# A change to a kernel

A Trainium2 kernel in Tile. Each change is traced through the code before it is run; then its result is given, and at the end why.

## The inputs

From the reference program:

~~~python
D_MODEL = 1024
BATCH = 1
SEQ = 512
DEPTH = 1
HEAD_DIM = 64
GRID_W = 64
NA_HEADS = 8
NA_WIN_ROWS = 8
NA_WIN_COLS = 16
NA_QCOL_BLOCK = 16
NA_KCOL_BLOCK = NA_QCOL_BLOCK + NA_WIN_COLS
DIL_CONFIGS = ((128, 1), (512, 4), (2048, 16))
DIL_HEADS_PER_GROUP = 4
DIL_N_GROUPS = len(DIL_CONFIGS)
DIL_QBLOCK = 64
ROT_DIM = HEAD_DIM // 4
ROPE_THETA = 500000.0
NA_WIDTH = NA_HEADS * HEAD_DIM
DIL_WIDTH = DIL_N_GROUPS * DIL_HEADS_PER_GROUP * HEAD_DIM
DIL_OUT_WIDTH = DIL_HEADS_PER_GROUP * HEAD_DIM
IN_WIDTH = 3 * NA_WIDTH + 3 * DIL_WIDTH + 2 * D_MODEL
PEER_HEADS = 8
PEER_NKEYS = 128
PEER_NEXPERTS = PEER_NKEYS * PEER_NKEYS
PEER_QDIM = 256
PEER_TOPK = 16
PEER_CHUNK = 256
PLE_DIM = 256
RMS_EPS = 1e-6
DEPTH_2 = 2
CHUNK = 64
N_EVEN = (DEPTH_2 + 1) // 2
N_ODD = DEPTH_2 // 2
DIFF_HEADS = 4
DIFF_HEAD_DIM = 64
DIFF_V_DIM = 2 * DIFF_HEAD_DIM
DIFF_WIDTH = DIFF_HEADS * DIFF_V_DIM
Q_BLOCK = 128
POOL_WINDOWS = (2, 4, 8, 16)
POOL_GROUPS = len(POOL_WINDOWS)
def setup_inputs(seed=0):
    out = dict(first_inputs(seed))
    for name, value in second_inputs(seed + 1).items():
        if name != "x":
            out[name + "_2"] = value
    return out
def setup_inputs(seed=0):
    import zlib
    import numpy as np
    out = dict(_drawn_inputs(seed))
    spreads = {}
    factors = {'qk_norm_dil': 2.931,
     'norm_ple': 3.419,
     'norm_final_2': 8.08,
     'ab_lambda_2': 3.387,
     'ab_subln_2': 5.201,
     'gla_b_gk_2': 3.288,
     'gla_norm_2': 27.522,
     'norm_ffn_2': 3.887}
    for name, (base, spread) in spreads.items():
        noise = np.random.default_rng([zlib.crc32(name.encode()), seed]).standard_normal(out[name].shape)
        drawn = base * np.exp(spread * noise) if base else spread * noise
        out[name] = jnp.asarray(drawn.astype(out[name].dtype))
    for name, factor in factors.items():
        out[name] = (out[name] * factor).astype(out[name].dtype)
    return out
~~~

## The kernel

This version passes the check below. Parts that the changes do not touch are left out, as marked.

~~~python
import itertools
import math
from contextlib import ExitStack
import numpy as np
import concourse.bass as bass
import concourse.tile as tile
from concourse import mybir
F32 = mybir.dt.float32
F32R = mybir.dt.float32r
F16 = mybir.dt.float16
I32 = mybir.dt.int32
U32 = mybir.dt.uint32
AF = mybir.ActivationFunctionType
OP = mybir.AluOpType
AX = mybir.AxisListType
PSUM = bass.MemoryType.PSUM
D = 1024
T = 512
EPS = 1e-6
SUMS, SPREAD = 21, 24
NA_TICKS, D_TICKS = (2,), (1, 1, 2)
AB_ORDER = [(w[0], int(w[1])) for w in "q0 k0 q1 k1 q2 k2 q3 k3 v0 v1 v2 v3 u3 u2 u1 u0".split()]
AB_OUT = [(w[0], int(w[1])) for w in "a0 a1 a2 a3 b3 b2 b1 b0".split()]
NEG = -1.0e30
SP = 128
ND = T - SP
class Net:
    def __init__(self, tc, ctx, a, units):
        self.tc, self.nc, self.a = tc, tc.nc, a
        P = lambda name, bufs, **k: ctx.enter_context(tc.tile_pool(name=name, bufs=bufs, **k))
        self.cpool = P("const", 1)
        self.wraw = P("wraw", 4)
        self.wsp = P("wsp", 3)
        self.hp = P("hp", 16)
        self.xp = P("xp", 8)
        self.st = P("st", 8)
        self.ps = P("ps", 1, space=PSUM)
        ctx.enter_context(tc.manual_schedule())
        self.n_names = 0
        self.units = units
        self.loaded = self.hi_to = self.lo_to = self.taken = 0
        self.raw, self.hl = {}, {}
        self.hi_eng, self.lo_eng = "act", "dve"
        self.chains, self.launchers = [], []
        self.n_mm = 6
        self.width = T
        self.mm_done, self.timed, self.pend = 0, [], None
    def nm(self, s="t"):
        self.n_names += 1
        return f"{s}{self.n_names}"
    def psum(self, tag, shape=(128, 512)):
        bufs = {"mm": 2, "s": 2, "pt": 2, "o": 1, "n": 1}[tag]
        return self.ps.tile(list(shape), F32, tag=tag, bufs=bufs, name=self.nm(tag))
    def slot(self, s="t", dt=F32):
        return self.slots.tile([128, 512], dt, tag="slot", name=self.nm(s))
    def pairs(self, n, s):
        return [(self.slot(s, F32R), self.slot(s, F32R)) for _ in range(n)]
    def small(self, n, s="s"):
        return self.st.tile([128, n], F32, tag=f"small{n}", name=self.nm(s))
    def const(self, name, shape, dt=F32):
        return self.cpool.tile(list(shape), dt, tag=name, name=name)
    def load_const(self, name, eng):
        src = self.a[name]
        t = self.const("c_" + name, src.shape)
        eng.dma_start(t, src)
        return t
    def _load(self, eng=None):
        i = self.loaded
        if i < len(self.units):
            t = self.wraw.tile([128, 1024], F32, tag="raw", name=self.nm("raw"))[:, 0:self.units[i].shape[-1]]
            (eng or self.nc.sync).dma_start(t, self.units[i])
            self.raw[i] = t
        self.loaded += 1
    def _hi(self):
        i = self.hi_to
        if i < len(self.units):
            h = self.wsp.tile([128, 1024], F32R, tag="wh", name=self.nm("wh"), bufs=4)[:, 0:self.raw[i].shape[-1]]
            self.round_hi(h, self.raw[i], self.hi_eng)
            self.hl[i] = h
        self.hi_to += 1
    def _lo(self):
        i = self.lo_to
        if i < len(self.units):
            r, h = self.raw.pop(i), self.hl[i]
            l = self.wsp.tile([128, 1024], F32R, tag="wl", name=self.nm("wl"))[:, 0:r.shape[-1]]
            eng = self.nc.gpsimd if self.lo_eng == "pool" else self.nc.vector
            eng.tensor_tensor(l, r, h.bitcast(F32), OP.subtract)
            self.hl[i] = (h, l)
        self.lo_to += 1
    def round_hi(self, h, x, eng="act"):
        if eng == "act":
            self.nc.scalar.activation(h, x, AF.Copy)
        else:
            self.nc.vector.tensor_copy(h, x)
    def take(self):
        i = self.taken
        while self.lo_to <= i + 2:
            while self.hi_to <= self.lo_to:
                self._hi()
            self._lo()
        while self.hi_to <= i + 3:
            self._hi()
        while self.loaded <= i + 6:
            self._load()
        self.taken += 1
        return self.hl.pop(i)
    def later(self, f, n=1):
        def gen():
            yield n
            f()
        self.spawn(gen())
    def hilo(self, x, hi, lo, eng="act", lag=False):
        self.round_hi(hi, x, eng)
        f = lambda: self.nc.vector.tensor_tensor(lo, x, hi.bitcast(F32), OP.subtract)
        self.later(f) if lag else f()
    def act_tile(self):
        return self.hp.tile([128, 1024], F32R, tag="a", name=self.nm("a"))
    def halves(self, t):
        b = t.bitcast(F16)
        return b[:, 0:1024], b[:, 1024:2048]
    def act_tiles(self, n):
        t = [self.act_tile() for _ in range(n)]
        return [(v[:, 0:512], v[:, 512:1024]) for v in t]
    def spawn(self, gen):
        self.chains.append([0, gen])
        self._step(self.chains[-1])
    def _step(self, ch):
        try:
            ch[0] = next(ch[1]) or 1
        except StopIteration:
            ch[0] = None
    def tick(self):
        for ch in list(self.chains) + self.launchers[:1]:
            ch[0] -= 1
            if ch[0] <= 0:
                self._step(ch)
        self.chains = [c for c in self.chains if c[0] is not None]
        self.launchers = [c for c in self.launchers if c[0] is not None]
    def drain(self):
        while self.chains or self.launchers:
            self.tick()
    def wait_for(self, d, i):
        def get():
            while i not in d:
                self.tick()
            return d[i]
        return get
    def launch(self, units, make, ticks):
        def gen():
            for u, n in zip(units, itertools.cycle(ticks)):
                self.spawn(make(u))
                if n:
                    yield n
        self.launchers.append([1, gen()])
    def mm3(self, ps, wh, wl, act, cols):
        K = len(act)
        for k in range(K):
            ah, al = act[k]() if callable(act[k]) else act[k]
            w = cols(wh, k)
            self.nc.tensor.matmul(ps, w, ah, start=(k == 0), stop=False)
            self.nc.tensor.matmul(ps, w, al, start=False, stop=False)
            self.nc.tensor.matmul(ps, cols(wl, k), ah, start=False, stop=(k == K - 1))
            self.counted()
    def counted(self, n=3):
        self.n_mm += n
        self.mm_done += n
        while self.timed and self.timed[0][0] <= self.mm_done:
            self.timed.pop(0)[1]()
        if self.n_mm >= 12:
            self.n_mm -= 12
            self.tick()
    def at(self, n, f):
        self.timed.append((self.mm_done + n, f))
        self.timed.sort(key=lambda e: e[0])
    def linear(self, act, n_tiles, evac):
        K = len(act)
        per = 1024 // (128 * K)
        c = 0
        while c < n_tiles:
            wh, wl = self.take()
            for s in range(min(per, n_tiles - c)):
                ps = self.psum("o" if self.pend == [] else "mm")[:, 0:self.width]
                self.mm3(ps, wh, wl, act,
                         lambda w, k: w[:, (k * per + s) * 128:(k * per + s + 1) * 128])
                if self.pend is None:
                    evac(c, ps)
                else:
                    self.pend.append((evac, c, ps))
                c += 1
    def norm_begin(self, gain):
        self.gain = gain
        self.g_act = self.act_tiles(8)
        self.ss = self.cpool.tile([128, 512], F32, tag="ss", name=self.nm("ss"))
        self.lows = []
# ... lines 195 to 199 left out
        def lo():
            nc.vector.scalar_tensor_tensor(l, x, g, h.bitcast(F32), OP.mult, OP.subtract)
# ... lines 202 to 215 left out
    def norm_sums(self):
        ps = self.psum("n")
        for i in range(4):
            self.nc.tensor.matmul(ps[:, i:i + 1], self.ss[:, i * 128:(i + 1) * 128], self.ones[:, 0:1], start=True, stop=True)
        self.rtok = self.keep(4, "rtok")
        self.rsqrt(self.rtok, ps[:, 0:4], 1.0 / D)
        return self.expand(self.rtok)
    def norm_spread(self, e):
        self.rstd = self.cpool.tile([128, 512], F32, tag="rstd", name=self.nm("rstd"))
        self.nc.scalar.activation(self.rstd, self.spread_ps(e), AF.Copy)
    def norm_start(self, hook=None, sums=SUMS, spread=SPREAD):
        def first():
            e = self.norm_sums()
            self.at(spread, lambda: second(e))
        def second(e):
            self.norm_spread(e)
            pend, self.pend = self.pend, None
            if hook is not None:
                hook()
            for evac, c, ps in pend:
                evac(c, ps)
        self.pend = []
        self.at(sums, first)
    def expand(self, r):
        e = self.slot("sp")
        self.nc.vector.tensor_copy(e.rearrange("p (i n) -> p i n", i=4), r[:, :, None].to_broadcast([128, 4, 128]))
        return e
    def spread_ps(self, e):
        ps = self.psum("n")
        for i in range(4):
            self.nc.tensor.transpose(ps[:, i * 128:(i + 1) * 128], e[:, i * 128:(i + 1) * 128], self.ident)
        return ps
    def rsqrt(self, out, x, scale, eps=EPS):
        self.rsqrt_b(out, *self.rsqrt_a(x, scale, eps))
    def rsqrt_a(self, x, scale, eps=EPS):
        nc = self.nc
        n = x.shape[-1]
        v, y = self.small(n), self.small(n)
        nc.vector.tensor_scalar(v, x, scale, eps, OP.mult, OP.add)
        nc.scalar.activation(y, v, AF.Sqrt)
        return v, y
    def rsqrt_b(self, out, v, y):
        nc = self.nc
        nc.vector.reciprocal(y, y)
        nc.vector.tensor_tensor(v, v, y, OP.mult)
        nc.vector.tensor_tensor(v, v, y, OP.mult)
        nc.vector.tensor_scalar(v, v, -0.5, 1.5, OP.mult, OP.add)
        nc.vector.tensor_tensor(out, y, v, OP.mult)
    def keep(self, n, s):
        return self.cpool.tile([128, n], F32, tag=s, name=self.nm(s))
    def setup(self):
        nc = self.nc
        self.gains = self.load_const("gains", self.nc.sync)
        self.x = [self.xp.tile([128, 512], F32, tag="x", name=self.nm("x")) for c in range(8)]
        io = self.cpool.tile([128, 512], F32, tag="ss", name="io")[:, 0:128]
# ... lines 271 to 281 left out
    def tok_major(self, ps, out=lambda t: t, in_=lambda t: t):
        t = self.slot("t")
        self.nc.scalar.activation(out(t), in_(ps), AF.Copy)
        yield 2
        pt = self.psum("pt")
        for j in range(4):
            self.nc.tensor.transpose(pt[:, j * 128:(j + 1) * 128], t[:, j * 128:(j + 1) * 128], self.ident)
        return pt
    def v_tok(self, ps, r, dst, out=lambda t: t, in_=lambda t: t):
        def chain():
            pt = yield from self.tok_major(ps, out, in_)
            v = dst()
            self.nc.vector.tensor_tensor(v.rearrange("p (i d) -> p i d", i=4), pt.rearrange("p (i d) -> p i d", i=4),
                                         r()[:, :, None].to_broadcast([128, 4, 128]), OP.mult)
        self.spawn(chain())
    def row_sums(self, ps, cols, sq, start=True, stop=True):
        for i in range(4):
            self.nc.tensor.matmul(ps[:, cols[i]:cols[i] + 1], sq[:, i * 128:(i + 1) * 128], self.ones[:, 0:1],
                                  start=start, stop=stop)
    def mix1(self, ctx):
        nc = self.nc
        self.slots = ctx.enter_context(self.tc.tile_pool(name="slot1", bufs=35))
        gp = ctx.enter_context(self.tc.tile_pool(name="gp1", bufs=2))
        slot, pairs = self.slot, self.pairs
        t2x = lambda s: self.xp.tile([128, 512], F32, tag="x", name=self.nm(s))
# ... lines 307 to 317 left out
        def squares():
            s2 = [self.ss, slot("ss2")]
            for c in range(8):
                sq = s2[c] if c < 2 else slot("sq")
                nc.scalar.activation(sq, self.x[c], AF.Square)
                if c >= 2:
                    nc.vector.tensor_tensor(s2[c % 2], s2[c % 2], sq, OP.add)
                if c == 1:
                    yield 1
            nc.vector.tensor_tensor(self.ss, self.ss, s2[1], OP.add)
# ... lines 328 to 333 left out
        def tables():
            yield 8
            R = rope.rearrange("p (o i d) -> p o i d", o=2, i=4)
            G = fg.rearrange("p (g d) -> p g d", g=3)
# ... lines 338 to 352 left out
        O = {"nat": (nat_out, nat_out), "na": (na_out, na_in), "res": (res_out, res_in)}
# ... lines 354 to 374 left out
        def qk_group(n, gi, order, table, dst):
            sums = gp.tile([128, n * 8], F32, tag="sums", name=self.nm("sums"))
            toks = {}
            orders = [order(c) for c in range(n)]
            def first(c, ps):
                pt = yield from self.tok_major(ps, *O[orders[c]])
                sq, x = slot("sq"), slot("xt")
                nc.scalar.activation(x, pt, AF.Copy)
                nc.scalar.activation(sq, pt, AF.Square)
                nc.vector.tensor_reduce(sums[:, c * 8:(c + 1) * 8], sq.rearrange("p (i d) -> p i d", d=64), AX.X, OP.add)
                toks[c] = x
                if c == n - 1:
                    self.spawn(factors())
# ... lines 388 to 403 left out
            def last(c):
# ... lines 405 to 407 left out
                if table is not None:
                    T_ = rt[:, table(c)]
# ... lines 410 to 426 left out
        def v_unit(order, dst):
            return lambda c, ps: self.v_tok(ps, lambda: rtok[order(c)], lambda: dst.setdefault(c, slot("V")), *O[order(c)])
# ... lines 429 to 434 left out
            def evac(c, ps):
                def chain():
                    t = slot("t")
                    out, in_ = O[order]
                    nc.scalar.activation(out(t), in_(ps), AF.Copy)
                    for d, off, n, r in ((dst, 0, 4, order), (dst2, 64, 3, order + "+")):
                        yield 2
                        pt = self.psum("pt")
                        for j in range(n):
                            nc.tensor.transpose(pt[:, j * 128:(j + 1) * 128], t[:, off + j * 128:off + (j + 1) * 128], self.ident)
                        d[c] = slot("V")
                        v3 = lambda x: x[:, 0:n * 128].rearrange("p (i d) -> p i d", i=n)
                        nc.vector.tensor_tensor(v3(d[c]), v3(pt), rtok[r][:, 0:n, None].to_broadcast([128, n, 128]), OP.mult)
                self.spawn(chain())
# ... lines 449 to 454 left out
        def scores(parts, bias, m):
            ps = [self.psum("s") for _ in range(2)]
            n = 256 // len(parts)
            for i, (q, k) in enumerate(parts):
                for hh in range(2):
                    nc.tensor.matmul(ps[hh][:, i * n:(i + 1) * n], q[half(hh)], k[half(hh)], start=True, stop=True)
            s = slot("S")
            for hh in range(2):
                nc.vector.scalar_tensor_tensor(s[:, hh * 256:(hh + 1) * 256], ps[hh][:, 0:256], 0.125, bias[hh], OP.mult, OP.add)
            nc.vector.tensor_reduce(m, s.rearrange("p (h n) -> p h n", h=2), AX.X, OP.max, negate=True)
            return s
        def unit(first, last, ready=lambda u: True):
            def make(u):
# ... lines 468 to 481 left out
                P = slot("PT")
# ... lines 483 to 493 left out
        def accumulate(key, j, parts):
            if key not in acc:
                acc[key] = self.psum("o")
            for i, (v, P) in enumerate(parts):
                for hh in range(2):
                    nc.tensor.matmul(acc[key][half(hh), j * 128:(j + 1) * 128], v[:, half(hh)], P[hh],
                                     start=(i == 0), stop=(i == len(parts) - 1))
            return acc.pop(key) if j == 3 else None
        def window(V, V2, j):
            v, b = (V2, j - 1) if j in (1, 2) else (V, 2 * (j // 3))
            return tile_of(v, b), tile_of(v, b + 1)
        def na_bias(h):
            if h < 8 and h not in bias_t:
                b = slot("bias"), slot("bias")
                nc.sync.dma_start(b[0], self.a["nab"][h][:, 0:512])
                nc.sync.dma_start(b[1][:, 0:256], self.a["nab"][h][:, 512:768])
                bias_t[h] = (b[0][:, 0:256], b[1][:, 0:256], b[1][:, 0:256], b[0][:, 256:512])
        def na_first(u):
            hp, j = u
            for h in range(2 * hp, 2 * hp + 4):
                na_bias(h)
            m = self.small(2)
            s = scores([(tile_of(qn[hp], j), kn[hp][:, k0[j]:k0[j] + 256])], [bias_t[2 * hp + hh][j] for hh in range(2)], m)
            return s, m, self.small(2)
        def na_last(u, P):
            hp, j = u
            o = accumulate(hp, j, list(zip(window(VN[hp], VO[hp], j), P)))
            if o is not None:
                hi, lo = o_na[hp] = self.act_tiles(1)[0]
                v = lambda t: t.rearrange("p (r c) -> p c r", r=8)
                src = o.rearrange("p (c r) -> p c r", r=8)
                nc.scalar.activation(v(hi), src, AF.Copy)
                nc.vector.tensor_tensor(v(lo), src, v(hi.bitcast(F32)), OP.subtract)
        def launch_na():
            while len(kn) < 4:
                yield 1
            self.launch([(hp, j) for hp in range(4) for j in range(4)],
                        unit(na_first, na_last, lambda u: u[0] in VO), NA_TICKS)
        self.spawn(launch_na())
        self.linear(act, 4, v_window(VN, VO, "na"))
        o_kind = {}
        def d_first(u):
            hp, kind, i = u
            if kind == 0:
                parts = [(tile_of(qd[hp], i), kd[hp][:, k0[i]:k0[i] + 256])]
            else:
                parts = [(tile_of(qd[g * 2 + hp], i), tile_of(kd[g * 2 + hp], i)) for g in (1, 2)]
            m = nmax[:, kind, hp, :, i]
            s = scores(parts, [mB if kind else bias_d[i]] * 2, m)
            return s, m, zsum[:, kind, hp, :, i]
        def d_last(u, P):
            hp, kind, i = u
            v = (tile_of(VD[2 + hp], i), tile_of(VD[4 + hp], i)) if kind else window(VD[hp], VDO[hp], i)
            o = accumulate(("d", hp, kind), i, list(zip(v, P)))
            if o is not None:
                t = o_kind[hp, kind] = slot("o")
                if kind == 0:
                    nc.scalar.activation(t, o, AF.Copy)
                else:
                    nc.scalar.activation(t.rearrange("p (m r) -> p r m", r=4), o.rearrange("p (r m) -> p r m", r=4), AF.Copy)
                    self.spawn(merge(hp))
        def merge(hp):
            o0, o1 = o_kind.pop((hp, 0)), o_kind.pop((hp, 1))
            L = stat[:, 80 + 16 * hp:96 + 16 * hp]
# ... lines 558 to 562 left out
            for k in range(2):
                e = slot("e")
                nc.vector.tensor_copy(e.rearrange("p (i h d) -> p i h d", i=4, h=2),
                                      L4[:, k].rearrange("p h i -> p i h")[:, :, :, None].to_broadcast([128, 4, 2, 64]))
                es.append(e)
            nc.gpsimd.tensor_tensor(o0, o0, o1, OP.subtract)
            yield 1
            w = slot("w")
# ... lines 571 to 589 left out
        order = lambda c: "res" if c >= 2 else "nat"
        self.linear(act, 6, qk_group(6, 2, order, lambda c: 0 if c >= 2 else 2, qd))
        self.linear(act, 6, qk_group(6, 3, order, lambda c: 1 if c >= 2 else 3, kd))
        def launch_d():
            while len(kd) < 6:
                yield 1
            self.launch([(hp, k, i) for hp in range(2) for k in range(2) for i in range(4)],
                        unit(d_first, d_last, lambda u: (4 + u[0] in VD if u[1] else u[0] in VDO)), D_TICKS)
        self.spawn(launch_d())
        self.linear(act, 2, v_window(VD, VDO, "nat"))
        self.linear(act, 4, lambda c, ps: v_unit(lambda c: "res", VD)(2 + c, ps))
        gate = {}
        def evac_gate(c, ps):
            g = slot("g")
            nc.vector.tensor_tensor(g, ps, self.rstd, OP.mult)
            nc.scalar.activation(g, g, AF.Tanh, scale=0.5)
            gate[c] = g
        self.linear(act, 16, evac_gate)
        w_na, w_dil = ([self.wait_for(o, i) for i in range(n)] for o, n in ((o_na, 4), (o_dil, 2)))
        mg = []
        def evac_na(c, ps):
            nc.vector.scalar_tensor_tensor(gate[c], gate[c], 1.0, ps, OP.add, OP.mult)
        def evac_dil(c, ps):
            g, g2 = gate[c], gate[c + 8]
            nc.vector.scalar_tensor_tensor(g2, g2, 1.0, ps, OP.add, OP.mult)
            nc.vector.tensor_tensor(g, g, g2, OP.add)
            mg.extend(self.act_tiles(1))
            if c < 7:
                self.hilo(g, *mg[c], lag=True)
            else:
                self.hilo(g, *mg[c], eng="dve")
# ... lines 621 to 629 left out
    def peer(self, ctx):
        nc = self.nc
        fix = ctx.enter_context(self.tc.tile_pool(name="fix2", bufs=1))
        big = ctx.enter_context(self.tc.tile_pool(name="big2", bufs=2))
        dram = ctx.enter_context(self.tc.tile_pool(name="dram2", bufs=1, space=bass.MemoryType.DRAM))
        u_ctx = ExitStack()
        self.slots = u_ctx.enter_context(self.tc.tile_pool(name="slot2", bufs=19))
# ... lines 637 to 639 left out
        fixed = lambda name, n, dt=F32: fix.tile([128, n], dt, tag=name, name=name)
# ... lines 641 to 643 left out
        nc.scalar.dma_start(keys[:, 0:256], self.a["keys"])
        nc.gpsimd.iota(iota2, pattern=[[1, 128], [0, 2]], base=0, channel_multiplier=0, allow_small_or_imprecise_dtypes=True)
        nc.gpsimd.iota(io16, pattern=[[1, 16]], base=0, channel_multiplier=0, allow_small_or_imprecise_dtypes=True)
        hh = []
        def parts(t):
            return t[:, 0:ND], t[:, ND:2 * ND]
        def true_h():
            yield 4
            ts = []
            for c in range(8):
                hh.append(parts(self.act_tile()))
                t = slot("th")
                nc.vector.scalar_tensor_tensor(t, self.x[c], self.gain[:, c:c + 1], self.rstd, OP.mult, OP.mult)
                self.hilo(t[:, SP:], *hh[c], lag=True)
                ts.append(t)
                yield 2
                if c % 4 == 3:
                    pt = self.psum("pt")
                    for j in range(4):
                        nc.tensor.transpose(pt[:, j * 128:(j + 1) * 128], ts[j][:, 0:SP], self.ident)
                    nc.scalar.activation(h_tok[:, (c - 3) * 128:(c + 1) * 128], pt, AF.Copy)
                    ts = []
        VI = [slot("VI") for _ in range(4)]
        U = [v.bitcast(U32) for v in VI]
        v_at = lambda i, half, h: i_at(VI, i, half, h)
        def i_at(t, i, half, h, base=0):
            b = base + half * 128 + h * 16
            return t[i][:, b:b + 16]
        done = []
        def top16(it):
            for v, ix, s, r in it:
                nc.vector.max(v[:, 0:8], s)
            for v, ix, s, r in it:
                nc.vector.max_index(ix[:, 0:8], v[:, 0:8], s)
            for v, ix, s, r in it:
                nc.vector.match_replace(r, v[:, 0:8], s, -3.0e38)
            for v, ix, s, r in it:
                nc.vector.max(v[:, 8:16], r)
            for v, ix, s, r in it:
                nc.vector.max_index(ix[:, 8:16], v[:, 8:16], r)
        def query(c, ps):
            h, half = divmod(c, 2)
            def chain():
                q = slot("q")
                nc.scalar.activation(q, ps, AF.Copy)
                yield 2
                pq = self.psum("pt")
                for i in range(4):
                    nc.tensor.matmul(pq[:, i * 128:(i + 1) * 128], q[:, i * 128:(i + 1) * 128],
                                     keys[:, half * 128:half * 128 + 128], start=True, stop=True)
                sc = slot("sc")
                nc.scalar.activation(sc, pq, AF.Copy)
                yield 1
                s2 = slot("sc2")
                for i0 in (0, 2):
                    it = []
                    for i in (i0, i0 + 1):
                        it.append((i_at(VI, i, half, h), i_at(U, i, half, h, 256), sc[:, i * 128:(i + 1) * 128],
                                   s2[:, i * 128:(i + 1) * 128]))
                    top16(it)
                    if i0 == 0:
                        yield 1
                done.append(c)
            self.spawn(chain())
        sel = {}
        def select(i):
# ... lines 710 to 714 left out
            SC, PO = sp[:, 0:128].rearrange("p (h s) -> p h s", h=8), sp.bitcast(U32)[:, 128:256].rearrange("p (h s) -> p h s", h=8)
# ... lines 716 to 736 left out
            P = sp.bitcast(I32)[:, 128:256]
# ... lines 738 to 759 left out
            for half in range(2):
                tab = fi[:, half * 128:(half + 1) * 128].rearrange("p (h a) -> p h a", h=8)
                for hp in range(4):
# ... lines 763 to 766 left out
                    e4 = e.rearrange("p (h s a) -> p h s a", h=2, s=16)
                    nc.gpsimd.tensor_tensor(e4, e4, tab[:, 2 * hp:2 * hp + 2, None, :].to_broadcast([128, 2, 16, 16]), OP.mult)
                    todo.append((half, hp, e3))
                    if len(todo) > 2:
                        hf, h2, e_ = todo.pop(0)
                        nc.vector.tensor_reduce(idx[:, hf * 128 + h2 * 32:hf * 128 + h2 * 32 + 32], e_, AX.X, OP.add)
# ... lines 773 to 780 left out
            pt = self.psum("pt")
            for k, t in enumerate((idx[:, 0:128], idx[:, 128:256], g)):
                nc.tensor.transpose(pt[:, k * 128:(k + 1) * 128], t, self.ident)
            o = slot("idxT").bitcast(F16)
            nc.scalar.activation(o[:, 0:256], pt[:, 0:256], AF.Copy)
            nc.scalar.activation(o[:, 256:384], pt[:, 256:384], AF.Copy, scale=2.0 ** 14)
            nc.vector.scalar_tensor_tensor(o[:, 384:512], pt[:, 256:384], 2.0 ** 14, o[:, 256:384], OP.mult, OP.subtract)
            sel[i] = o
        TB = 24
        Gd = dram.tile([ND // TB, 128, 128, TB], F32, name="Gd")
        ad = dram.tile([128, 128, ND], F32, name="ad")
        def g_products(st, t0, o1, parts, block):
            yield 1
            for b in range(2):
                pg = self.psum("s")
                for k in range(4):
                    for n, r in enumerate(parts):
                        nc.tensor.matmul(pg[:, k * 128:(k + 1) * 128], o1[:, 2 * b + k // 2, :, k % 2], r[:, 2 * b + k // 2, :, k % 2],
                                         start=(n == 0), stop=(n == 1))
                nc.scalar.activation(st[:, :, t0 + 4 * b:t0 + 4 * b + 4].rearrange("p i t -> p t i"),
                                     pg.rearrange("p (t i) -> p t i", t=4), AF.Copy, scale=2.0 ** -14)
                yield 1
            if block is not None:
                nc.scalar.dma_start(Gd[block], st)
        st = {}
        def build_g(i):
            o = sel.pop(i)
            it = iota2.rearrange("p (i t) -> p i t", t=2)[:, None].to_broadcast([128, 4, 128, 2])
            for t in range(0, 128, 8):
                block, t0 = divmod((i - 1) * 128 + t, TB)
                if t0 == 0:
                    st[block] = big.tile([128, 128, TB], F32, tag="big", name=self.nm("st"))
                room = [v for _ in range(2) for v in self.halves(self.act_tile())]
                o1, r1, r2, o2 = (v.rearrange("p (b i t) -> p b i t", b=4, t=2) for v in room)
                col = lambda j: o[:, j * 128 + t:j * 128 + t + 8].rearrange("p (b t) -> p b t", b=4)[
                    :, :, None, :].to_broadcast([128, 4, 128, 2])
                nc.vector.tensor_tensor(o1, it, col(0), OP.is_equal)
                nc.vector.tensor_tensor(o2, it, col(1), OP.is_equal)
                yield 2
                for j, r in enumerate((r1, r2)):
                    nc.vector.tensor_tensor(r, o2, col(2 + j), OP.mult)
                self.spawn(g_products(st[block], t0, o1, (r1, r2), block if t0 == TB - 8 else None))
                yield 1 + (t // 8) % 2
        self.pace = 3
        def routing():
            while len(done) < 16:
                yield 1
            yield from select(0)
            self.spawn(fetched())
            yield from select(1)
            for i in range(1, 4):
                nxt = select(i + 1) if i < 3 else None
                for n, w in enumerate(build_g(i)):
                    if nxt is not None and n % 2 == 0:
                        if next(nxt, "end") == "end":
                            nxt = None
                    yield w
                if nxt is not None:
                    yield from nxt
            yield 3
            self.pace = 1
            yield from load_g(0)
            yield 2
            self.spawn(prepare(0))
            yield from load_g(1)
        gather = {"tile": lambda: self.hp.tile([128, D], F32, tag="a", name=self.nm("row"))}
        y_done = []
        PACES = itertools.cycle((2, 2, 1, 2, 1))
        def fetched():
            jobs = [(m, k) for m in "uv" for k in range(128)]
            rows = {}
            def fetch(n):
                if n < len(jobs):
                    m, k = jobs[n]
                    rows[n] = gather["tile"]()
                    nc.gpsimd.indirect_dma_start(rows[n], None, self.a["rows_" + m],
                                                 bass.IndirectOffsetOnAxis(ap=at[:, k:k + 1], axis=0))
            for n in range(3):
                fetch(n)
            for n, (m, k) in enumerate(jobs):
                yield self.pace or next(PACES)
                r = rows.pop(n)
                if m == "u":
                    nc.vector.scalar_tensor_tensor(r, r, 1.0, h_tok, OP.mult, OP.mult, accum_out=a_tok[:, k:k + 1])
                elif k == 0:
                    nc.vector.tensor_scalar(y_tok, r, w_tok[:, 0:1], None, OP.mult)
                else:
                    nc.vector.scalar_tensor_tensor(y_tok, r, w_tok[:, k:k + 1], y_tok, OP.mult, OP.add)
                fetch(n + 3)
                if m == "u" and k % 32 == 31:
                    b = slice(k - 31, k + 1)
                    nc.scalar.activation(a_tok[:, b], a_tok[:, b], AF.Gelu)
                    nc.vector.tensor_tensor(w_tok[:, b], w_tok[:, b], a_tok[:, b], OP.mult)
            for b in range(2):
                yield 1
                pt = self.psum("pt")
                for j in range(4):
                    c = 4 * b + j
                    nc.tensor.transpose(pt[:, j * 128:(j + 1) * 128], y_tok[:, c * 128:(c + 1) * 128], self.ident)
                for j in range(4):
                    x = self.x[4 * b + j][:, 0:SP]
                    nc.vector.tensor_tensor(x, pt[:, j * 128:(j + 1) * 128], x, OP.add)
            y_done.append(1)
        self.norm_start(lambda: self.spawn(true_h()))
        self.linear(act, 16, query)
        while len(hh) < 8:
            self.tick()
        C, G, ready = {}, {}, {g: 0 for g in range(16)}
        def load_g(g):
            G[g] = big.tile([128, ND // TB, 8 * TB], F32, tag="big", name=self.nm("G"))
            for q in range(0, ND // TB, 4):
                nc.sync.dma_start(G[g][:, q:q + 4, :].rearrange("p b (i t) -> p b i t", t=TB),
                                  Gd[q:q + 4, :, g * 8:(g + 1) * 8, :].rearrange("b p i t -> p b i t"))
                yield 2
        def prepare(g):
            if g:
                C[g] = [parts(self.act_tile()) for _ in range(8)]
            else:
                C[g] = [tuple(v[:, 0:ND] for v in p) for p in pairs(8, "C")]
            gt = G.pop(g)
            src = {}
            def fetch(k):
                if k < 8:
                    src[k] = self.slot("ar")[:, 0:ND]
                    nc.sync.dma_start(src[k], ad[g * 8 + k])
            def split(k, a):
                self.round_hi(C[g][k][0], a)
                yield 1
                nc.vector.tensor_tensor(C[g][k][1], a, C[g][k][0].bitcast(F32), OP.subtract)
                ready[g] += 1
            def split_later(k, a):
                yield 1
                yield from split(k, a)
            fetch(0)
            fetch(1)
            for k in range(8):
                fetch(k + 2)
                yield 2 if k % 3 else 1
                a = src.pop(k)
                v = a.rearrange("p (b t) -> p b t", t=TB)
                nc.gpsimd.tensor_tensor(v, v, gt[:, :, k * TB:(k + 1) * TB], OP.mult)
                self.spawn(split_later(k, a))
        self.spawn(routing())
        self.width = ND
        def gelu(c, ps):
            a = slot("a")[:, 0:ND]
            nc.scalar.activation(a, ps, AF.Gelu)
            nc.scalar.dma_start(ad[c], a)
        def until(f):
            while not f():
                self.tick()
        for c in range(128):
            self.linear(hh, 1, lambda _, ps, c=c: gelu(c, ps))
        self.pace = None
        for g in range(16):
            last = g == 15
            until(lambda: ready[g] == 8)
            if g == 1:
                u_ctx.close()
                self.slots = ctx.enter_context(self.tc.tile_pool(name="slot3", bufs=7))
                rows = ctx.enter_context(self.tc.tile_pool(name="rows3", bufs=6))
                wide = lambda dt=F32: rows.tile([128, D], dt, tag="row", name=self.nm("row"))
                gather["tile"] = wide
            def evac(c, ps):
                x = self.x[c][:, SP:]
                nc.vector.tensor_tensor(x, ps, x, OP.add)
                if last:
                    if c == 0:
                        self.norm_begin(self.gains[:, 16:24])
                    self.norm_chunk(c)
            if not last:
                self.spawn(prepare(g + 1))
                if g < 14:
                    self.spawn(load_g(g + 2))
            else:
                until(lambda: y_done)
                pp = []
                for k in range(2):
                    p = h_tok[:, k * 512:(k + 1) * 512]
                    nc.scalar.dma_start(p, self.a["p"][k])
                    t = wide(F32R)
                    pp.append((t[:, 0:512], t[:, 512:1024]))
                    self.hilo(p, *pp[k])
            for c in range(8):
                self.linear_one(C[g], c, evac)
            C.pop(g)
        self.width = T
        t = [y_tok, h_tok, wide(), wide()]
        self.ple(pp, [v[:, k * 512:(k + 1) * 512] for v in t for k in range(2)])
    def linear_one(self, act, c, evac):
        self.linear(act, 1, lambda _, ps: evac(c, ps))
    def peer_units(self):
        a = self.a
        return [a[n][i] for n, k in (("peer_w_query", 16), ("peer_u", 128), ("peer_v", 128)) for i in range(k)]
    def ple(self, pp, pw):
        nc = self.nc
        slot = self.slot
        act = self.g_act
        def evac_p(c, ps):
            nc.scalar.activation(pw[c], ps, AF.Copy)
        self.at(SUMS, lambda: self.at(SPREAD, lambda e=self.norm_sums(): self.norm_spread(e)))
        self.linear(pp, 8, evac_p)
        def evac(c, ps):
            t, x = slot("t"), self.x[c]
            nc.vector.tensor_tensor(t, ps, self.rstd, OP.mult)
            nc.scalar.activation(t, t, AF.Tanh, scale=0.5)
            nc.vector.scalar_tensor_tensor(t, t, 1.0, pw[c], OP.add, OP.mult)
            nc.vector.scalar_tensor_tensor(x, t, 0.5, x, OP.mult, OP.add)
            if c == 0:
                self.norm_begin(self.gains[:, 24:32])
            self.norm_chunk(c)
        self.linear(act, 8, evac)
    def mix2(self, ctx):
        nc = self.nc
        self.slots = ctx.enter_context(self.tc.tile_pool(name="slot4", bufs=36))
# ... lines 996 to 999 left out
        for dst, name in ((lamv, "lambda"), (mdiag, "mdiag"), (sub, "subln"), (psc, "pool_scale"), (inv, "inv")):
            nc.gpsimd.dma_start(dst, self.a[name])
        pw = slot("pw")
        nc.gpsimd.dma_start(pw, self.a["pool_w"])
        lt = slot("lt")
        nlam = self.keep(1, "nlam")
        def lam():
            l4 = lamv.rearrange("p (k d) -> p k d", k=4)
            nc.vector.tensor_tensor(lt[:, 0:128].rearrange("p (k d) -> p k d", k=2), l4[:, 0:4:2], l4[:, 1:4:2], OP.mult)
            e = self.small(2)
            nc.vector.tensor_reduce(e, lt[:, 0:128].rearrange("p (k d) -> p k d", k=2), AX.X, OP.add)
            nc.scalar.activation(e, e, AF.Exp)
            nc.vector.tensor_tensor(nlam, e[:, 1:2], e[:, 0:1], OP.subtract)
            nc.vector.tensor_scalar(nlam, nlam, -0.2, None, OP.add)
        q, k, V, acc = {}, {}, {}, {}
        out_a, out_b = {}, {}
        def scaled(dst, c, ps):
            t = slot("qk")
            if dst is q:
                nc.vector.scalar_tensor_tensor(t, ps, 0.125, self.rstd, OP.mult, OP.mult)
            else:
                nc.vector.tensor_tensor(t, ps, self.rstd, OP.mult)
            dst[c] = t
        def pool(g, ps):
# ... lines 1024 to 1026 left out
            def chain():
                s, sh = u, 1
                while sh < w:
                    yield 1
                    n = slot("ws")
                    nc.gpsimd.tensor_copy(n[:, 0:sh], s[:, 0:sh])
                    nc.gpsimd.tensor_tensor(n[:, sh:512], s[:, sh:512], s[:, 0:512 - sh], OP.add)
                    s, sh = n, sh * 2
                yield 1
# ... lines 1036 to 1045 left out
                nc.vector.scalar_tensor_tensor(l, p2, psc[:, g:g + 1], h.bitcast(F32), OP.mult, OP.subtract)
            self.spawn(chain())
        def attend(u):
            h, i = u
            n = (i + 1) * 128
            S, z = [], []
            for m in range(2):
# ... lines 1053 to 1059 left out
                nc.scalar.activation(s[:, :n], ps[:, :n], AF.Exp, bias=mx, accum_out=zz)
                S.append(s[:, :n])
                z.append(zz)
            yield 1
            nc.vector.reciprocal(z[1], z[1])
# ... lines 1065 to 1072 left out
            PT = slot("PT")
            nc.scalar.activation(PT[:, :n], pt[:, :n], AF.Copy)
            yield 1
            while h not in V:
                yield 1
            if h not in acc:
                acc[h] = self.psum("o")
            for j in range(i + 1):
# ... lines 1081 to 1084 left out
            o, sq = slot("o"), slot("sq")
            src = acc.pop(h)
            nc.scalar.activation(sq, src, AF.Square)
            nc.scalar.activation(o, src, AF.Copy)
            yield 1
            pn = self.psum("n")
# ... lines 1091 to 1099 left out
        def attention():
            for h in range(4):
                while h not in k:
                    yield 1
                for i in range(4):
                    self.spawn(attend((h, i)))
                    yield 1
        self.norm_start()
        self.spawn(attention())
        v_unit = lambda c, ps: self.v_tok(ps, lambda: self.rtok, lambda: V.setdefault(c, slot("V")))
# ... lines 1110 to 1116 left out
    def gla_early(self):
        nc = self.nc
        w = self.slot("wk")
        nc.gpsimd.dma_start(w[:, 0:128], self.a["w_gk"])
        self.wk = self.const("wk", (128, 256), F32R)
        def split():
            yield 20
            x = w[:, 0:128].rearrange("p (k n) -> p k n", n=16)
            v = self.wk.rearrange("p (k w n) -> p w k n", w=2, n=16)
            nc.scalar.activation(v[:, 0], x, AF.Copy)
            nc.vector.tensor_tensor(v[:, 1], x, v[:, 0].bitcast(F32), OP.subtract)
        self.spawn(split())
    def ffn(self, ctx, gain, name, out=None):
        nc = self.nc
        self.slots = ctx.enter_context(self.tc.tile_pool(name=name, bufs=36))
        slot = self.slot
        act = self.g_act
        hid = {}
        def up(g):
            hid[g] = self.act_tiles(8) if g % 2 == 0 else self.pairs(8, "hid")
            def evac(c, ps):
                t = slot("t")
                nc.vector.scalar_tensor_tensor(t, ps, 0.0, self.rstd, OP.max, OP.mult)
                nc.scalar.activation(t, t, AF.Square)
                if c < 7:
                    self.hilo(t, *hid[g][c], lag=True)
                else:
                    self.hilo(t, *hid[g][c])
            self.linear(act, 8, evac)
        def down(g):
            if g == 3:
                self.residual(hid[g], gain, last=gain is None)
            else:
                self.linear(hid[g], 8, lambda c, ps: nc.vector.tensor_tensor(self.x[c], ps, self.x[c], OP.add))
            del hid[g]
# ... lines 1152 to 1164 left out
    def ffn_units(self, i):
        w1, w2 = self.a[f"ffn_w1_{i}"], self.a[f"ffn_w2_{i}"]
        up = lambda g: [w1[g * 8 + c] for c in range(8)]
        down = lambda g: [w2[g * 8 + c] for c in range(8)]
        return up(0) + up(1) + down(0) + up(2) + down(1) + up(3) + down(2) + down(3)
    def gla(self, ctx):
        nc = self.nc
        self.slots = ctx.enter_context(self.tc.tile_pool(name="slot6", bufs=37))
# ... lines 1173 to 1175 left out
        up, b_gk, gn = c1[0:32, 0:512], self.keep(4, "b_gk"), self.keep(8, "gn")
# ... lines 1177 to 1189 left out
        ps = self.psum("o")
# ... lines 1191 to 1196 left out
        def evac_low(_, ps):
            nc.vector.tensor_tensor(low[0:32], ps[0:32], self.rstd[0:32], OP.mult)
            self.spawn(decay())
# ... lines 1200 to 1220 left out
        def head(h):
# ... lines 1222 to 1258 left out
            for t in range(9):
                yield 1
                for l, step in ((t - 3, 3), (t - 2, 2), (t - 1, 1), (t, 0)):
                    if not 0 <= l < 6:
                        continue
                    L = 32 >> l
# ... lines 1265 to 1342 left out
            def chain():
                yield 1
                nc.vector.scalar_tensor_tensor(g, th, 1.0, g, OP.add, OP.mult)
                while c // 2 not in oo:
                    yield 1
                nc.vector.tensor_tensor(g, g, oo[c // 2][c % 2], OP.mult)
                o = self.act_tiles(1)[0]
                self.round_hi(o[0], g)
                yield 1
                nc.vector.tensor_tensor(o[1], g, o[0].bitcast(F32), OP.subtract)
                out[c] = o
            self.spawn(chain())
        def scaled(dst, h, ps, f):
            t = slot("qk")
            if f is None:
                nc.vector.tensor_tensor(t, ps, self.rstd, OP.mult)
            else:
                nc.vector.scalar_tensor_tensor(t, ps, f, self.rstd, OP.mult, OP.mult)
            dst[h] = t
# ... lines 1362 to 1366 left out
        def new_v(c):
            if c % 2 == 0:
                vt[c // 2] = self.hp.tile([128, 1024], F32, tag="a", name=self.nm("V"))
            V[c] = vt[c // 2][:, (c % 2) * 512:(c % 2) * 512 + 512]
            return V[c]
# ... lines 1372 to 1375 left out
    def final_chunk(self, c):
        nc = self.nc
        if c == 0:
            self.xg = {}
            self.ss = self.cpool.tile([128, 512], F32, tag="ss", name=self.nm("ss"))
# ... lines 1381 to 1393 left out
        ps = self.psum("n")
# ... lines 1395 to 1412 left out
    def load_x(self):
        self.x = [self.xp.tile([128, 512], F32, tag="x", name=self.nm("x")) for c in range(8)]
        for c in range(8):
            self.nc.sync.dma_start(self.x[c], self.a["x"][c])
    def residual(self, act, gain, scale=None, last=False):
        nc = self.nc
        def evac(c, ps):
            x = self.x[c]
            if scale is None:
                nc.vector.tensor_tensor(x, ps, x, OP.add)
            else:
                nc.vector.scalar_tensor_tensor(x, ps, scale, x, OP.mult, OP.add)
            if last:
                self.final_chunk(c)
            else:
                if c == 0:
                    self.norm_begin(gain)
                self.norm_chunk(c)
        self.linear(act, 8, evac)
def w_units(w):
    K, N = w.shape
    n = 1024 // (K // 128)
    return np.ascontiguousarray(w.reshape(K // 128, 128, N // n, n).transpose(2, 1, 0, 3).reshape(N // n, 128, 1024))
def cols8(g):
    return g.reshape(-1, 128).T
def host(i):
# ... lines 1439 to 1450 left out
    o["qkg"] = np.stack([np.tile(v, 2) for v in (n[0], n[1], np.where(rot, f(1), d[0]), np.where(rot, f(1), d[1]))], 1)
    o["fg"] = np.tile(np.concatenate([d[0, :16], d[1, :16], d[1, :16]])[None], (128, 1))
# ... lines 1453 to 1487 left out
    o["lambda"] = np.tile(i["ab_lambda_2"][0].reshape(1, 256), (128, 1))
# ... lines 1489 to 1492 left out
    o["inv"] = np.tile((f(1) / np.arange(1, 17, dtype=f))[None], (128, 1))
# ... lines 1494 to 1506 left out
    for l in range(6):
        L = 32 >> l
# ... lines 1509 to 1526 left out
def kernel(**inputs):
# ... lines 1528 to 1532 left out
    for n, v in arrays.items():
        feeds[f"in_{n}_dram"] = v
        aps[n] = nc.dram_tensor(f"in_{n}_dram", v.shape, mybir.dt.from_np(v.dtype), kind="ExternalInput").ap()
    out = nc.dram_tensor("out_0_dram", (8, 128, T), F32, kind="ExternalOutput").ap()
# ... lines 1537 to 1541 left out
~~~

## The check

Each version is built for the chip and then run in the instruction-level simulator with its race detector on. The run must end, and the outputs must be finite and agree with the reference within bounds. A version can fail by a data race, a semaphore race, a deadlock, NaN or inf, wrong values, a read of memory that it has not written, or a refusal by the build. The simulator fills memory that was never written with NaN and refuses most reads of bytes that still belong to an earlier tile. Tile gives a tile its slot at its first write; tiles of one tag take their slots in the order in which the code first writes them, while other ready work may be reordered; a deadlock over slots is found when the kernel is built.

## Change 1, to the kernel above

~~~diff
--- before.py
+++ after.py
@@ -24,6 +24,7 @@
 NEG = -1.0e30
 SP = 128
 ND = T - SP
+LEAD = 6
 class Net:
     def __init__(self, tc, ctx, a, units):
         self.tc, self.nc, self.a = tc, tc.nc, a
@@ -656,7 +657,7 @@
                 nc.vector.scalar_tensor_tensor(t, self.x[c], self.gain[:, c:c + 1], self.rstd, OP.mult, OP.mult)
                 self.hilo(t[:, SP:], *hh[c], lag=True)
                 ts.append(t)
-                yield 2
+                yield 1
                 if c % 4 == 3:
                     pt = self.psum("pt")
                     for j in range(4):
@@ -787,7 +788,7 @@
             nc.vector.scalar_tensor_tensor(o[:, 384:512], pt[:, 256:384], 2.0 ** 14, o[:, 256:384], OP.mult, OP.subtract)
             sel[i] = o
         TB = 24
-        Gd = dram.tile([ND // TB, 128, 128, TB], F32, name="Gd")
+        Gd = dram.tile([16, 128, ND // TB, 8 * TB], F32, name="Gd")
         ad = dram.tile([128, 128, ND], F32, name="ad")
         def g_products(st, t0, o1, parts, block):
             yield 1
@@ -801,7 +802,7 @@
                                      pg.rearrange("p (t i) -> p t i", t=4), AF.Copy, scale=2.0 ** -14)
                 yield 1
             if block is not None:
-                nc.scalar.dma_start(Gd[block], st)
+                nc.scalar.dma_start(Gd[:, :, block, :].rearrange("g p n -> p g n"), st.rearrange("p (g i) t -> p g (i t)", g=16))
         st = {}
         def build_g(i):
             o = sel.pop(i)
@@ -834,6 +835,8 @@
                     if nxt is not None and n % 2 == 0:
                         if next(nxt, "end") == "end":
                             nxt = None
+                    if i == 2 and nxt is None:
+                        self.pace = 2
                     yield w
                 if nxt is not None:
                     yield from nxt
@@ -845,7 +848,10 @@
             yield from load_g(1)
         gather = {"tile": lambda: self.hp.tile([128, D], F32, tag="a", name=self.nm("row"))}
         y_done = []
-        PACES = itertools.cycle((2, 2, 1, 2, 1))
+        left = []
+        def spread(jobs, ticks):
+            for n in range(jobs):
+                yield (n + 1) * ticks // jobs - n * ticks // jobs
         def fetched():
             jobs = [(m, k) for m in "uv" for k in range(128)]
             rows = {}
@@ -858,7 +864,9 @@
             for n in range(3):
                 fetch(n)
             for n, (m, k) in enumerate(jobs):
-                yield self.pace or next(PACES)
+                if self.pace is None and not left:
+                    left.append(spread(len(jobs) - n, 228))
+                yield next(left[0], 1) if left else self.pace
                 r = rows.pop(n)
                 if m == "u":
                     nc.vector.scalar_tensor_tensor(r, r, 1.0, h_tok, OP.mult, OP.mult, accum_out=a_tok[:, k:k + 1])
@@ -881,16 +889,11 @@
                     x = self.x[4 * b + j][:, 0:SP]
                     nc.vector.tensor_tensor(x, pt[:, j * 128:(j + 1) * 128], x, OP.add)
             y_done.append(1)
-        self.norm_start(lambda: self.spawn(true_h()))
-        self.linear(act, 16, query)
-        while len(hh) < 8:
-            self.tick()
         C, G, ready = {}, {}, {g: 0 for g in range(16)}
         def load_g(g):
             G[g] = big.tile([128, ND // TB, 8 * TB], F32, tag="big", name=self.nm("G"))
-            for q in range(0, ND // TB, 4):
-                nc.sync.dma_start(G[g][:, q:q + 4, :].rearrange("p b (i t) -> p b i t", t=TB),
-                                  Gd[q:q + 4, :, g * 8:(g + 1) * 8, :].rearrange("b p i t -> p b i t"))
+            for q in range(0, 128, 32):
+                nc.scalar.dma_start(G[g][q:q + 32], Gd[g, q:q + 32])
                 yield 2
         def prepare(g):
             if g:
@@ -902,7 +905,7 @@
             def fetch(k):
                 if k < 8:
                     src[k] = self.slot("ar")[:, 0:ND]
-                    nc.sync.dma_start(src[k], ad[g * 8 + k])
+                    (nc.scalar if g > 1 else nc.sync).dma_start(src[k], ad[g * 8 + k])
             def split(k, a):
                 self.round_hi(C[g][k][0], a)
                 yield 1
@@ -918,10 +921,9 @@
                 yield 2 if k % 3 else 1
                 a = src.pop(k)
                 v = a.rearrange("p (b t) -> p b t", t=TB)
-                nc.gpsimd.tensor_tensor(v, v, gt[:, :, k * TB:(k + 1) * TB], OP.mult)
+                nc.vector.tensor_tensor(v, v, gt[:, :, k * TB:(k + 1) * TB], OP.mult)
                 self.spawn(split_later(k, a))
         self.spawn(routing())
-        self.width = ND
         def gelu(c, ps):
             a = slot("a")[:, 0:ND]
             nc.scalar.activation(a, ps, AF.Gelu)
@@ -929,8 +931,19 @@
         def until(f):
             while not f():
                 self.tick()
-        for c in range(128):
-            self.linear(hh, 1, lambda _, ps, c=c: gelu(c, ps))
+        def up(c):
+            self.width = ND
+            self.linear(hh, 1, lambda _, ps: gelu(c, ps))
+            self.width = T
+        self.norm_start(lambda: self.spawn(true_h()))
+        for c in range(16):
+            self.linear(act, 1, lambda _, ps, c=c: query(c, ps))
+            if c >= LEAD:
+                until(lambda: len(hh) == 8)
+                up(c - LEAD)
+        for c in range(16 - LEAD, 128):
+            up(c)
+        self.width = ND
         self.pace = None
         for g in range(16):
             last = g == 15
@@ -971,7 +984,10 @@
         self.linear(act, 1, lambda _, ps: evac(c, ps))
     def peer_units(self):
         a = self.a
-        return [a[n][i] for n, k in (("peer_w_query", 16), ("peer_u", 128), ("peer_v", 128)) for i in range(k)]
+        q, u, v = ([a[n][i] for i in range(k)] for n, k in (("peer_w_query", 16), ("peer_u", 128), ("peer_v", 128)))
+        for c in range(LEAD, 16):
+            q.insert(2 * c - LEAD + 1, u[c - LEAD])
+        return q + u[16 - LEAD:] + v
     def ple(self, pp, pw):
         nc = self.nc
         slot = self.slot
~~~

### Trace

1. Hunks in order.
- `LEAD = 6`: a constant.
- `true_h`: `yield 2` becomes `yield 1`; touches `hh`, slots "th", PSUM "pt".
- `Gd` becomes `[16, 128, 16, 192]`.
- `g_products`: the store of `st` is permuted to the new layout, still on the scalar queue.
- `routing`: `self.pace = 2` once `nxt` is used up in `i == 2`.
- `PACES` goes; `left` and `spread` set the pace of `fetched`.
- `load_g`: four loads of 32 partitions on `nc.scalar`; before, four loads of 4 blocks on sync.
- `prepare`: the `ad` fetch moves to `nc.scalar` for g > 1; the product moves from gpsimd to vector.
- Queries and `up` are interleaved, `self.width` toggles, and `routing` is spawned earlier.
- `peer_units`: the weight order is interleaved.

2. Weight order. `q.insert(2 * c - LEAD + 1, u[c - LEAD])`: c=6 inserts u0 at 7, after q0..q6. c=7 inserts u1 at 9, after q7 at index 8. c=15 inserts u9 at 25, behind q15 at 24. Then come `u[10:]` and v. Consumption is query(c), then `up(c - 6)` from c=6, then `up(10)` to `up(127)`. The two match trip by trip. K=8 gives `per` = 1, so each `linear(...,1,...)` takes one unit.

3. Postponed evacuation. `norm_start` sets `pend = []`. Query 0 uses "o" and appends `(evac, 0, ps)`; that lambda has c=0 bound by `c=c`. `first` fires at 21 matmuls and `second` at 45, inside query 1 (matmuls 25 to 48). `pend` is then None, so query 1 evacuates directly. No `up` runs with `pend` open.

4. Is `hh` complete when `up(0)` reads it? `true_h` starts at matmul 45, waits 4 ticks, then appends one chunk a tick. hh[7] arrives near tick 11, about matmul 177; query 6 ends at 168, so `until(lambda: len(hh) == 8)` ticks on to it. The low half is emitted a tick after the append (`lag=True`). hh[6]'s low part is emitted in the tick that appends hh[7]. hh[7]'s needs one more tick, and `up(0)` reads it only at k=7, after 21 counted matmuls. `counted` ticks every 12, so the write precedes the read in program order.

5. `hp`, 16 buffers. `act` holds 8 and `hh` 8 until query 15. Rows and `build_g` rooms start only after `len(done) == 16`, when every read of `act` has been issued. No seventeenth tile is needed early.

6. `slot2`, 19 buffers, during interleaving. VI takes 4, `keys` 1, `th` at most 5, the spread tile 1, query chains about 5, gelu's `a` about 1 or 2. That stays below 19, and queries from c=6 come every 4 ticks instead of 2.

7. Width. `up` sets ND, then T afterwards; queries see T. `self.width = ND` precedes the g loop. Chains do not call `linear`, so ticks inside `up` do not see the wrong width.

8. Gd layout. The store's destination `Gd[:, :, block, :]` is [16,128,192], permuted to [128,16,192]. The source `"p (g i) t -> p g (i t)"` is 128 = 16*8 and 8*24 = 192: the same shape. `load_g` copies `Gd[g, q:q+32]`, [32,16,192], into `G[g][q:q+32]`. Element (p, block, i*24+t) is what `gt[:, :, k * TB:(k + 1) * TB]` wants. With 2048 runs a store is far from the 65,535 descriptors per engine that the Trainium skill's DMA page allows.

9. Are all stores emitted before the first load? The last `g_products` is spawned at tick s and stores at s+3. `build_g` yields 2 there (t//8 = 15), then `yield 3` puts `load_g(0)` at s+5. Its four loads and `yield 2` precede `prepare(0)`. For G[1], the loads take 6 ticks, while `prepare(1)` waits for `ready[0] == 8`, about 15 ticks. Later groups have a whole group of 16 ticks. Loads follow writes through the tracked DRAM tile.

10. Does the scalar queue block itself with `ad` fetches? Products in `prepare` fall at ticks 1,3,5,6,8,10,11,13, and subtractions two ticks later. Fetch 3 is at tick 1, fetch 4 at 3, 5 at 5, 6 at 6, 7 at 8. Tiles with release not yet emitted: 4, 5, 5, 5, 5. `slot3` has 7, and the next group starts only after all eight subtractions. So ScalarE never waits for a slot freed through a later ScalarE rounding.

11. Group 1 in `slot2`: C[0] holds 16, leaving 3 for `ar`, so fetch 3 does wait for subtraction 0. It stays on sync (`g > 1` is false). That subtraction needs the vector product and a scalar rounding, both from loads already issued. Weight loads behind the wait are rounded three takes (six ticks) after their issue, while subtraction 0 comes two ticks after fetch 3. No cycle.

12. `load_g(g+2)` on scalar waits for the big slot of G[g]. The vector products that free it were all emitted, because `ready[g] == 8`. The vector product has float SBUF operands at partition 0, in place at equal addresses: legal.

13. Pace. `self.pace is None and not left` fills `left` before the yield, so the pace is always defined, and 0 becomes 1 through `or 1`. If `routing` sets 1 late, `left` still rules once filled.

14. Can a slower gather strand `hp` rows at g=1? C[1] holds 8 and old rows 3, leaving 5. C[2][5] is first written about tick 11, [6] at 12, [7] at 14. Three rows must be consumed by then, which holds up to about 4.5 ticks per job. That would need fewer than about 50 jobs left of 256. The three `build_g` runs take 168 ticks of about 236; paces of 3, 2, then 1 leave well over 100 jobs on any plausible length of the partly unseen `select`. So about 2 ticks per job, and the rows are gone in time.

15. End of `fetched`: 228 ticks plus two, against 240 ticks before g=15; `until(lambda: y_done)` covers any excess. `h_tok` is reused for `p` only after it.

16. Forecast. No fault is found. The riskiest new access is the `ad` fetch on the scalar queue, which would deadlock with 3 free slots; `(nc.scalar if g > 1 else nc.sync)` with `bufs=7` closes it. What remains uncertain is the unseen length of `select`. A pass is expected.

Verdict before the run: it passes the check (chance of passing: 86 in 100).

### Result

The version passed the check. It also gave the right result on a Trainium2 chip.

## Why change 1 passed

A near version read memory that it had not written, or went out of bounds:

~~~text
RuntimeError: Attempt to read data for sbuf tensor VI814_3911 (id: 593) accessed memory that's potentially conflicting with
  - S655_2987 (line 56, 
~~~

From that version to this one:

~~~diff
--- before.py
+++ after.py
@@ -938,5 +938,5 @@
         self.norm_start(lambda: self.spawn(true_h()))
         for c in range(16):
-            self.linear(act, 1, lambda _, ps: query(c, ps))
+            self.linear(act, 1, lambda _, ps, c=c: query(c, ps))
             if c >= LEAD:
                 until(lambda: len(hh) == 8)
~~~

The easiest place to break is the rewritten query loop. `linear(act, 1, ...)` always passes index 0, so the query's index (head and half, by `divmod(c, 2)`) comes from the loop variable. Query 0 is also not evacuated at once: with `self.pend == []` its lambda is stored by `self.pend.append((evac, c, ps))`. `second` calls it at the 45th matmul, inside query 1 (matmuls 25 to 48), when the loop's `c` is already 1. `lambda _, ps, c=c: query(c, ps)` freezes the 0.

Without `c=c`, the stored call becomes `query(1, ps)`. `query(1)` then runs twice and `query(0)` never. Columns 0:16 and 256:272 of the four `VI` tiles, half 0 of head 0, stay unwritten. `done` still gets 16 entries, so `while len(done) < 16` lets `select(0)` start.

The message names a read of `VI814_3911` that conflicts with `S655_2987`, whose bytes still lie under the unwritten part. The reader is likely `select`, whose lines are left out. Every other query is evacuated within its own trip, so only the first is exposed. In the earlier kernel one `self.linear(act, 16, query)` handed the true index to `pend`. The rule comes from the code and Python's late binding; the message confirms it.

The trace in hindsight. The forecast was right. Step 3 decided it: it saw that query 0 waits in `pend` and that "that lambda has c=0 bound by `c=c`", which is the single difference from the near version. Step 16 ranks the scalar-queue fetch as the riskiest access, though the near version shows that the postponed query was the tighter place. Step 14 rests on a guess about the partly left-out `select`. The pass settles its row-stranding doubt and, with the clean chip run, the new `Gd` layout and the moved queues of steps 8 to 12. The deadlock with three free slots in step 16 is not run.

To carry over. When one call over many tiles is split into a Python loop of single-tile calls, check which callbacks are postponed past their own trip, here through `pend`, and that each binds its loop index when it is created.
